# Pacing of the input-statistics job over the first projections, and scheduling priority of the FFN input transposes

A Trainium2 kernel in Tile, reviewed for correctness before it was run.

## The reference

~~~python
import math
import jax, jax.numpy as jnp
from jax import lax
import numpy as np
D_MODEL = 2048
BATCH = 1
SEQ = 256
DEPTH = 1
MLA_HEADS = 8
Q_LORA = 512
KV_LORA = 512
QK_NOPE = 128
QK_ROPE = 64
V_DIM = 128
ROPE_THETA = 10000.0
Q_BLOCK = 128
DIL_HEADS = 8
DIL_DIM = 128
DIL_PATTERNS = ((128, 1), (512, 4), (2048, 16))
DIL_BLOCK = 64
N_BRANCH = 2
D_FF = -(-8 * D_MODEL // (3 * 256)) * 256
RMS_EPS = 1e-6
NEG_INF = -1e30
D_IN = Q_LORA + KV_LORA + QK_ROPE + 3 * DIL_HEADS * DIL_DIM + N_BRANCH * D_MODEL
kernel_name = "hybrid_mla_dilated_gated_encoder"
def rms_norm(x, g):
    xf = x.astype(jnp.float32)
    y = xf * lax.rsqrt(jnp.mean(xf * xf, axis=-1, keepdims=True) + RMS_EPS)
    return (y * g.astype(jnp.float32)).astype(x.dtype)
def rope_tables(seq):
    inv = ROPE_THETA ** (-jnp.arange(0, QK_ROPE, 2, dtype=jnp.float32) / QK_ROPE)
    ang = jnp.arange(seq, dtype=jnp.float32)[:, None] * inv[None, :]
    return jnp.cos(ang), jnp.sin(ang)
def apply_rope(x, cos, sin):
    x1, x2 = jnp.split(x, 2, axis=-1)
    c = cos.astype(x.dtype)
    s = sin.astype(x.dtype)
    return jnp.concatenate([x1 * c - x2 * s, x1 * s + x2 * c], axis=-1)
def alibi_slopes(n_heads):
    return jnp.power(2.0, -8.0 * jnp.arange(1, n_heads + 1, dtype=jnp.float32) / n_heads)
def mla_attention(q_nope, q_rope, k_nope, k_rope, v):
    B, S, H, _ = q_nope.shape
    nq = S // Q_BLOCK
    scale = (QK_NOPE + QK_ROPE) ** -0.5
    def to_blocks(t):
        return jnp.moveaxis(t.reshape(B, nq, Q_BLOCK, *t.shape[2:]), 1, 0)
    def attend(blk):
        qn, qr = blk
        s = (jnp.einsum('bqhd,bkhd->bhqk', qn, k_nope, preferred_element_type=jnp.float32)
             + jnp.einsum('bqhd,bkd->bhqk', qr, k_rope, preferred_element_type=jnp.float32)) * scale
        p = jax.nn.softmax(s, axis=-1).astype(v.dtype)
        return jnp.einsum('bhqk,bkhd->bqhd', p, v)
    o = lax.map(attend, (to_blocks(q_nope), to_blocks(q_rope)))
    return jnp.moveaxis(o, 0, 1).reshape(B, S, H, v.shape[-1])
def strided_band_attention(q, k, v, slopes, n_side, dil):
    B, S, H, D = q.shape
    L = S // dil
    nb = -(-L // DIL_BLOCK)
    Lp = nb * DIL_BLOCK
    def to_sub(t):
        return t.reshape(B, L, dil, H, D).transpose(0, 2, 1, 3, 4)
    qs = jnp.pad(to_sub(q), ((0, 0), (0, 0), (0, Lp - L), (0, 0), (0, 0)))
    qs = qs.reshape(B, dil, nb, DIL_BLOCK, H, D)
    def windows(t):
        tp = jnp.pad(to_sub(t), ((0, 0), (0, 0), (DIL_BLOCK, DIL_BLOCK + Lp - L), (0, 0), (0, 0)))
        tb = tp.reshape(B, dil, nb + 2, DIL_BLOCK, H, D)
        return jnp.concatenate([tb[:, :, :-2], tb[:, :, 1:-1], tb[:, :, 2:]], axis=3)
    kw = windows(k)
    vw = windows(v)
    qi = jnp.arange(DIL_BLOCK)[:, None]
    kj = jnp.arange(3 * DIL_BLOCK)[None, :]
    delta = kj - DIL_BLOCK - qi
    kpos = (jnp.arange(nb)[:, None] - 1) * DIL_BLOCK + jnp.arange(3 * DIL_BLOCK)[None, :]
    valid = (jnp.abs(delta) <= n_side)[None] & ((kpos >= 0) & (kpos < L))[:, None, :]
    bias = -slopes[:, None, None] * (dil * jnp.abs(delta)).astype(jnp.float32)[None]
    s = jnp.einsum('bcnqhd,bcnkhd->bcnhqk', qs, kw, preferred_element_type=jnp.float32) * (D ** -0.5)
    s = jnp.where(valid[:, None], s + bias, NEG_INF)
    m = jnp.max(s, axis=-1, keepdims=True)
    p = jnp.exp(s - m)
    l = jnp.sum(p, axis=-1)
    o = jnp.einsum('bcnhqk,bcnkhd->bcnqhd', p.astype(v.dtype), vw).astype(jnp.float32)
    o = o / jnp.swapaxes(l, -1, -2)[..., None]
    lse = jnp.swapaxes(m[..., 0] + jnp.log(l), -1, -2)
    o = o.reshape(B, dil, Lp, H, D)[:, :, :L].transpose(0, 2, 1, 3, 4).reshape(B, S, H, D)
    lse = lse.reshape(B, dil, Lp, H)[:, :, :L].transpose(0, 2, 1, 3).reshape(B, S, H)
    return o, lse
def dilated_attention(q, k, v):
    slopes = alibi_slopes(q.shape[2])
    outs, lses = [], []
    for window, dil in DIL_PATTERNS:
        o, lse = strided_band_attention(q, k, v, slopes, window // (2 * dil), dil)
        outs.append(o)
        lses.append(lse)
    w = jax.nn.softmax(jnp.stack(lses), axis=0)
    o = sum(w[g][..., None] * outs[g] for g in range(len(DIL_PATTERNS)))
    return o.astype(v.dtype)
def hybrid_layer(x, cos, sin, g_mix, w_in, b_gate, g_cq, w_uq, g_ckv, w_ukv,
                 g_q_nope, g_q_rope, g_k_nope, g_k_rope, g_q_dil, g_k_dil,
                 w_o_mla, w_o_dil, w_o, g_ffn, w_gate_up, w_down):
    B, S, _ = x.shape
    h = rms_norm(x, g_mix)
    proj = h @ w_in
    dh = DIL_HEADS * DIL_DIM
    cuts = np.cumsum([Q_LORA, KV_LORA, QK_ROPE, dh, dh, dh]).tolist()
    c_q, c_kv, k_r, q_d, k_d, v_d, gate = jnp.split(proj, cuts, axis=-1)
    q = (rms_norm(c_q, g_cq) @ w_uq).reshape(B, S, MLA_HEADS, QK_NOPE + QK_ROPE)
    q_nope, q_rope = jnp.split(q, [QK_NOPE], axis=-1)
    q_nope = rms_norm(q_nope, g_q_nope)
    q_rope = apply_rope(rms_norm(q_rope, g_q_rope), cos[:, None, :], sin[:, None, :])
    kv = (rms_norm(c_kv, g_ckv) @ w_ukv).reshape(B, S, MLA_HEADS, QK_NOPE + V_DIM)
    k_nope, v_a = jnp.split(kv, [QK_NOPE], axis=-1)
    k_nope = rms_norm(k_nope, g_k_nope)
    k_rope = apply_rope(rms_norm(k_r, g_k_rope), cos, sin)
    o_a = mla_attention(q_nope, q_rope, k_nope, k_rope, v_a)
    y_a = o_a.reshape(B, S, MLA_HEADS * V_DIM) @ w_o_mla
    qd = rms_norm(q_d.reshape(B, S, DIL_HEADS, DIL_DIM), g_q_dil)
    kd = rms_norm(k_d.reshape(B, S, DIL_HEADS, DIL_DIM), g_k_dil)
    vd = v_d.reshape(B, S, DIL_HEADS, DIL_DIM)
    o_b = dilated_attention(qd, kd, vd)
    y_b = o_b.reshape(B, S, dh) @ w_o_dil
    g = jax.nn.sigmoid((gate + b_gate).astype(jnp.float32)).astype(x.dtype)
    g = g.reshape(B, S, N_BRANCH, D_MODEL)
    x = x + (g[:, :, 0] * y_a + g[:, :, 1] * y_b) @ w_o
    gt, up = jnp.split(rms_norm(x, g_ffn) @ w_gate_up, 2, axis=-1)
    return x + (jax.nn.silu(gt) * up) @ w_down
def setup_inputs(seed: int = 0) -> dict:
    key = jax.random.key(seed)
    ks = jax.random.split(key, 22)
    def dense(k, fan_in, fan_out):
        return jax.random.normal(k, (DEPTH, fan_in, fan_out), jnp.float32) * fan_in ** -0.5
    def gain(k, n):
        return 1.0 + 0.05 * jax.random.normal(k, (DEPTH, n), jnp.float32)
    return {
        "x": jax.random.normal(ks[0], (BATCH, SEQ, D_MODEL), jnp.float32),
        "g_mix": gain(ks[1], D_MODEL),
        "w_in": dense(ks[2], D_MODEL, D_IN),
        "b_gate": 0.02 * jax.random.normal(ks[3], (DEPTH, N_BRANCH * D_MODEL), jnp.float32),
        "g_cq": gain(ks[4], Q_LORA),
        "w_uq": dense(ks[5], Q_LORA, MLA_HEADS * (QK_NOPE + QK_ROPE)),
        "g_ckv": gain(ks[6], KV_LORA),
        "w_ukv": dense(ks[7], KV_LORA, MLA_HEADS * (QK_NOPE + V_DIM)),
        "g_q_nope": gain(ks[8], QK_NOPE),
        "g_q_rope": gain(ks[9], QK_ROPE),
        "g_k_nope": gain(ks[10], QK_NOPE),
        "g_k_rope": gain(ks[11], QK_ROPE),
        "g_q_dil": gain(ks[12], DIL_DIM),
        "g_k_dil": gain(ks[13], DIL_DIM),
        "w_o_mla": dense(ks[14], MLA_HEADS * V_DIM, D_MODEL),
        "w_o_dil": dense(ks[15], DIL_HEADS * DIL_DIM, D_MODEL),
        "w_o": dense(ks[16], D_MODEL, D_MODEL),
        "g_ffn": gain(ks[17], D_MODEL),
        "w_gate_up": dense(ks[18], D_MODEL, 2 * D_FF),
        "w_down": dense(ks[19], D_FF, D_MODEL),
    }
def reference(x, g_mix, w_in, b_gate, g_cq, w_uq, g_ckv, w_ukv,
              g_q_nope, g_q_rope, g_k_nope, g_k_rope, g_q_dil, g_k_dil,
              w_o_mla, w_o_dil, w_o, g_ffn, w_gate_up, w_down):
    cos, sin = rope_tables(x.shape[1])
    for i in range(DEPTH):
        x = hybrid_layer(x, cos, sin, g_mix[i], w_in[i], b_gate[i], g_cq[i], w_uq[i],
                         g_ckv[i], w_ukv[i], g_q_nope[i], g_q_rope[i], g_k_nope[i],
                         g_k_rope[i], g_q_dil[i], g_k_dil[i], w_o_mla[i], w_o_dil[i],
                         w_o[i], g_ffn[i], w_gate_up[i], w_down[i])
    return x
_drawn_inputs = setup_inputs
def setup_inputs(seed=0):
    import zlib
    import numpy as np
    out = dict(_drawn_inputs(seed))
    spreads = {}
    factors = {'g_mix': 3.71,
     'b_gate': 8.0,
     'g_cq': 8.0,
     'g_ckv': 8.0,
     'g_q_nope': 8.0,
     'g_q_rope': 8.0,
     'g_k_nope': 8.0,
     'g_k_rope': 8.0,
     'g_q_dil': 8.0,
     'g_k_dil': 8.0,
     'g_ffn': 7.393}
    for name, (base, spread) in spreads.items():
        noise = np.random.default_rng([zlib.crc32(name.encode()), seed]).standard_normal(out[name].shape)
        drawn = base * np.exp(spread * noise) if base else spread * noise
        out[name] = __import__('jax').numpy.asarray(drawn.astype(out[name].dtype))
    for name, factor in factors.items():
        out[name] = (out[name] * factor).astype(out[name].dtype)
    return out
~~~

## The kernel before

This version read memory that it had not written, or went out of bounds:

~~~text
RuntimeError: Attempt to read data for sbuf tensor xn2_91 (id: 14) accessed memory that's partially uninitialized
~~~

~~~python
import math
from collections import deque
from contextlib import ExitStack
import numpy as np
import concourse.bass as bass
import concourse.tile as tile
from concourse import mybir
from concourse._compat import with_exitstack
from concourse.masks import make_identity
F32 = mybir.dt.float32
F32R = mybir.dt.float32r
AF = mybir.ActivationFunctionType
ALU = mybir.AluOpType
AX = mybir.AxisListType
PSUM = bass.MemoryType.PSUM
P = 128
S = 256
NT = S // P
DM = 2048
KD = DM // P
QL = 512
KVL = 512
H = 8
NOPE = 128
ROPE = 64
DFF = 5632
EPS = 1e-6
NEG = -1e30
PATTERNS = ((128, 1), (512, 4), (2048, 16))
MLA_SCALE = (NOPE + ROPE) ** -0.5
DIL_SCALE = 128 ** -0.5
OFF_B = QL + KVL
OFF_GATE = OFF_B + ROPE + 3 * H * 128
CK = 4
AHEAD = 2
PARTS = ((0, 3), (3, 5), (5, 7), (7, 9), (9, 11))
PRIO = 200
NPAIR = KD // 2
FAST = (2, 4, 6)
FAST_1 = FAST
EITHER = tuple(sorted(set(FAST) | set(FAST_1)))
class Job:
    def __init__(self, gen, after=()):
        self.gen, self.after, self.ready, self.done = gen, tuple(after), 0, False
    def runnable(self, step):
        return not self.done and self.ready <= step and all(a.done for a in self.after)
    def advance(self, step):
        try:
            gap = next(self.gen)
            self.ready = step + gap
        except StopIteration:
            self.done = True
    def finish(self, step):
        for a in self.after:
            a.finish(step)
        while not self.done:
            self.advance(step)
class Group:
    def __init__(self, w, c0, n, ks, lhs, evac, needs=None, sizes=None, fast=FAST):
        self.w, self.c0, self.n, self.ks = w, c0, n, ks
        self.lhs, self.evac, self.needs = lhs, evac, needs or {}
        self.sizes, self.fast = sizes, fast
class Quad:
    def __init__(self, group, i):
        self.group, self.i, self.fast = group, i, i in group.fast
        plain = [k for k in range(NPAIR) if k not in group.fast]
        self.first, self.last = i == plain[0], i == plain[-1]
        self.first_fast, self.last_fast = i == group.fast[0], i == group.fast[-1]
class Flag:
    def __init__(self):
        self.done = False
    def finish(self, step):
        assert self.done
    def advance(self, step):
        pass
@with_exitstack
def layer_kernel(ctx: ExitStack, tc: tile.TileContext, a: dict, out: bass.AP):
    nc = tc.nc
    cp = ctx.enter_context(tc.tile_pool(name="cp", bufs=1))
    tp = ctx.enter_context(tc.tile_pool(name="tp", bufs=28))
    xp = ctx.enter_context(tc.tile_pool(name="xp", bufs=3))
    wp = ctx.enter_context(tc.tile_pool(name="wp", bufs=6))
    sp = ctx.enter_context(tc.tile_pool(name="sp", bufs=4))
    psm = ctx.enter_context(tc.tile_pool(name="psm", bufs=2, space=PSUM))
    pss = ctx.enter_context(tc.tile_pool(name="pss", bufs=2, space=PSUM))
    in_order = ctx.enter_context(ExitStack())
    in_order.enter_context(tc.manual_schedule())
    def t4(shape, name, dt=F32):
        return tp.tile(shape, dt, name=name, tag="t4")
    def small(shape, name):
        return cp.tile(shape, F32, name=name)
    def w8(name):
        return wp.tile([P, 4, 512], F32R, name=name, tag="w8")
    held = {}
    spare = deque()
    def half_side(name):
        if not held:
            return side(name)[:, :512]
        spare.rotate(-1)
        return held["q"][spare[-1]]
    def hold_banks():
        for n in "AB":
            held[n] = psm.tile([P, NT, 512], F32, name=f"m{n}", tag="main")
        for n in "CD":
            held[n] = side(f"s{n}").rearrange("p (t n) -> p t n", t=NT)
        held["q"] = {m: held[n][:, i] for n, ms in (("A", (1, 6)), ("B", (7, 5)), ("C", (3, 2)), ("D", (4, 0)))
                     for i, m in enumerate(ms)}
        spare.extend((1, 6, 7, 5))
    def side(name):
        return pss.tile([P, 1024], F32, name=name, tag="side")
    def f32(ap):
        return ap.bitcast(F32)
    xd = a["x"][0].rearrange("(t p) d -> p t d", p=P)
    od = out[0].rearrange("(t p) d -> p t d", p=P)
    W = {n: a[n][0] for n in ("w_in", "w_uq", "w_ukv", "w_o_mla", "w_o_dil", "w_o", "w_gate_up", "w_down")}
    ident = small([P, P], "ident")
    make_identity(nc, ident)
    mhalf = small([P, 32], "mhalf")
    nc.gpsimd.memset(mhalf, -0.5)
    rows = [("g_cq", 4), ("g_ckv", 4), ("g_q_nope", 1), ("g_k_nope", 1), ("g_q_dil", 1), ("g_k_dil", 1), ("g_ffn", KD)]
    nrow = sum(n for _, n in rows)
    gmix_rows, grow = small([KD, P], "gmix_rows"), small([nrow, P], "grow")
    gmix, gcol = small([P, KD], "gmix"), small([P, nrow + 2], "gcol")
    gat, r0 = {}, 0
    for name, n in rows:
        gat[name] = r0
        r0 += n
    def load_rows():
        for name, n in rows:
            nc.gpsimd.dma_start(grow[gat[name]:gat[name] + n, :], a[name][0].rearrange("(k p) -> k p", p=P))
    xn = [t4([P, NT, 512], f"xn{c}") for c in range(4)]
    def load_x(lo, hi):
        nc.sync.dma_start(xn[lo // 512][:, :, lo % 512:(hi - 1) % 512 + 1], xd[:, :, lo:hi])
    nc.sync.dma_start(gmix_rows, a["g_mix"][0].rearrange("(k p) -> k p", p=P))
    load_x(0, 128)
    pg = side("pg")
    nc.tensor.transpose(pg[:, :KD], gmix_rows, ident[:KD, :KD])
    nc.scalar.copy(gmix, pg[:, :KD])
    gqk_mla, gqk_dil = gcol[:, nrow:nrow + 1], gcol[:, nrow + 1:nrow + 2]
    def job_gains():
        pg = side("pg2")
        nc.tensor.transpose(pg[:, :nrow], grow, ident[:nrow, :nrow])
        nc.scalar.copy(gcol[:, :nrow], pg[:, :nrow])
        nc.vector.tensor_mul(gqk_mla, gain("g_q_nope", 0), gain("g_k_nope", 0))
        nc.vector.tensor_mul(gqk_dil, gain("g_q_dil", 0), gain("g_k_dil", 0))
        return
        yield
    gains = Job(job_gains())
    def gain(name, k):
        if name == "g_mix":
            return gmix[:, k:k + 1]
        i = gat[name] + k
        return gcol[:, i:i + 1]
    def rstd_of(ss, d, name):
        n = math.prod(ss.shape[1:])
        v = small(list(ss.shape), name + "_v")
        r = small(list(ss.shape), name)
        nc.gpsimd.tensor_scalar(v, ss, 1.0 / d, EPS, op0=ALU.mult, op1=ALU.add)
        flat = (lambda z: z) if len(ss.shape) == 2 else (lambda z: z.rearrange("p a b -> p (a b)"))
        nc.gpsimd.tensor_tensor(flat(r), flat(v), mhalf[:, :n], op=ALU.pow)
        return r
    def split_evac(*parts):
        for hi, lo, ps, scale in parts:
            if scale is None:
                nc.scalar.copy(hi, ps)
            else:
                nc.scalar.activation(hi, ps, AF.Copy, scale=scale)
        for hi, lo, ps, scale in parts:
            if scale is None:
                nc.vector.tensor_sub(lo, ps, f32(hi))
            else:
                nc.vector.scalar_tensor_tensor(lo, ps, scale, f32(hi), op0=ALU.mult, op1=ALU.subtract)
    def split_pair(h, l, x):
        nc.scalar.copy(h, x)
        nc.vector.tensor_sub(l, x, f32(h))
    class Act:
        def __init__(self, name, nk):
            self.name, self.nk = name, nk
            self.h, self.l = {}, {}
        def tiles(self, q):
            if q not in self.h:
                self.h[q] = t4([P, 4, S], f"{self.name}h{q}", F32R)
                self.l[q] = t4([P, 4, S], f"{self.name}l{q}", F32R)
            return self.h[q], self.l[q]
        def __call__(self, k):
            return self.h[k // 4][:, k % 4, :], self.l[k // 4][:, k % 4, :]
    def transpose_in(act, k0, nk, src, gname=None):
        ps = side(f"tr_{act.name}{k0}").rearrange("p (k s) -> p k s", s=S)
        for k in range(nk):
            for t in range(NT):
                nc.tensor.transpose(ps[:, k, t * P:(t + 1) * P], src(t, k0 + k), ident)
        h, l = act.tiles(k0 // 4)
        o = k0 % 4
        if gname is None:
            split_evac((h[:, o:o + nk], l[:, o:o + nk], ps[:, :nk], None))
        else:
            split_evac(*((h[:, o + k], l[:, o + k], ps[:, k], gain(gname, k0 + k)) for k in range(nk)))
    xT = Act("xT", KD)
    def job_x(k0, nk):
        transpose_in(xT, k0, nk, lambda t, k: xn[k // 4][:, t, (k % 4) * P:(k % 4 + 1) * P], "g_mix")
        return
        yield
    xjobs, xjob_of = [], {}
    for k, nk in [(0, 1), (1, 1)] + [(k, 2) for k in range(2, KD, 2)]:
        xjobs.append(Job(job_x(k, nk)))
        for i in range(nk):
            xjob_of[k + i] = xjobs[-1]
    ssx = small([P, NT, 4], "ssx")
    st = {}
    def job_xstat():
        for c in range(4):
            sq = t4([P, NT, 512], f"sqx{c}")
            for t in range(NT):
                nc.scalar.activation(sq[:, t], xn[c][:, t], AF.Square, accum_out=ssx[:, t, c:c + 1])
            yield 2
        s2 = small([P, NT], "ssx2")
        nc.vector.tensor_reduce(s2, ssx, axis=AX.X, op=ALU.add)
        st["x"] = rstd_of(s2, DM, "rx")
    xstat = Job(job_xstat())
    jobs = deque()
    limited = deque()
    cT, latjob = {"cq": Act("cqT", 4), "ckv": Act("ckvT", 4)}, {}
    def job_lat(which, ps):
        c = t4([P, NT, 512], which)
        ss = small([P, NT], "ss" + which)
        sq = t4([P, NT, 512], "sq" + which)
        for t in range(NT):
            nc.vector.tensor_scalar_mul(c[:, t], ps[:, t], st["x"][:, t:t + 1])
            nc.scalar.activation(sq[:, t], c[:, t], AF.Square, accum_out=ss[:, t:t + 1])
        st[which] = rstd_of(ss, 512, "r" + which)
        yield 3
        transpose_in(cT[which], 0, 2, lambda t, k: c[:, t, k * P:(k + 1) * P], "g_" + which)
        yield 1
        transpose_in(cT[which], 2, 2, lambda t, k: c[:, t, k * P:(k + 1) * P], "g_" + which)
    def evac_lat(which):
        def evac(ps, step):
            latjob[which] = Job(job_lat(which, ps), [xstat, gains])
            latjob[which].ready = step
            jobs.append(latjob[which])
        return evac
    pb = {}
    segs = (("kr", 0, ROPE), ("qd", ROPE, 1024), ("kd", ROPE + 1024, 1024), ("vd", ROPE + 2048, 1024))
    def seg_tile(n):
        if n not in pb:
            if n == "kr":
                st["kr_tile"] = small([P, NT, ROPE], "kr")
                pb[n] = [st["kr_tile"][:, t] for t in range(NT)]
            elif n == "vd":
                pb[n] = [[t4([P, 1024], f"{n}{t}{c}", F32R) for c in "hl"] for t in range(NT)]
            else:
                pb[n] = [t4([P, 1024], f"{n}{t}") for t in range(NT)]
        return pb[n]
    bdone = {}
    def evac_b(j):
        lo, hi = 448 * j, 448 * (j + 1)
        def evac(ps, step):
            for n, o, w in segs:
                b, e = max(lo, o), min(hi, o + w)
                if b < e:
                    dst = seg_tile(n)
                    rs = [(ps[:, t, b - lo:e - lo], st["x"][:, t:t + 1]) for t in range(NT)]
                    if n == "vd":
                        split_evac(*((dst[t][0][:, b - o:e - o], dst[t][1][:, b - o:e - o], *rs[t]) for t in range(NT)))
                    else:
                        for t, (src, r) in enumerate(rs):
                            nc.scalar.activation(dst[t][:, b - o:e - o], src, AF.Copy, scale=r)
                    if e == o + w:
                        bdone[n].done = True
        return evac
    for n in ("kr", "qd", "kd", "vd"):
        bdone[n] = Flag()
    mla = {}
    def evac_uq(p):
        def evac(ps, step):
            mla["qk", p] = t4([P, 2, NT, 2, NOPE], f"qk{p}")
            mla["r", p] = t4([P, 4, NT, 2, ROPE], f"aux{p}")
            v = ps[:, :, :384].rearrange("p t (h d) -> p t h d", h=2)
            for t in range(NT):
                r = st["cq"][:, t:t + 1]
                nc.scalar.activation(mla["qk", p][:, 0, t], v[:, t, :, :NOPE], AF.Copy, scale=r)
                nc.vector.tensor_scalar_mul(mla["r", p][:, 0, t], v[:, t, :, NOPE:], r)
        return evac
    def evac_ukv(p):
        def evac(ps, step):
            mla["v", p] = t4([P, 2, NT, 2, 128], f"v{p}", F32R)
            v = ps.rearrange("p t (h d) -> p t h d", h=2)
            rs = [st["ckv"][:, t:t + 1] for t in range(NT)]
            for t in range(NT):
                nc.scalar.activation(mla["qk", p][:, 1, t], v[:, t, :, :NOPE], AF.Copy, scale=rs[t])
            split_evac(*((mla["v", p][:, 0, t], mla["v", p][:, 1, t], v[:, t, :, NOPE:], rs[t]) for t in range(NT)))
            attn["mla", p].ready = step + 1
            limited.append(attn["mla", p])
        return evac
    cosd = small([P, NT, ROPE], "cosd")
    sind = small([P, NT, ROPE], "sind")
    gr = small([P, 2, ROPE], "gr")
    rt = small([P, 4, NT, ROPE], "rt")
    tab = {}
    def load_late():
        nc.sync.dma_start(cosd, a["cosd"].rearrange("(t p) d -> p t d", p=P))
        nc.sync.dma_start(sind, a["sind"].rearrange("(t p) d -> p t d", p=P))
        for i, n in enumerate(("g_q_rope", "g_k_rope")):
            src = a[n][0]
            nc.sync.dma_start(gr[:, i, :], bass.AP(tensor=src.tensor, offset=src.offset, ap=[[0, P], [1, ROPE]]))
            for m, tb in enumerate((cosd, sind)):
                nc.vector.tensor_mul(rt[:, 2 * i + m], tb, gr[:, i, None, :].to_broadcast([P, NT, ROPE]))
    def rope(x, A, B, nh, i):
        c = rt[:, 2 * i, :, None, :].to_broadcast([P, NT, nh, ROPE])
        s = rt[:, 2 * i + 1, :, None, :].to_broadcast([P, NT, nh, ROPE])
        nc.vector.tensor_mul(A, x, c)
        nc.vector.tensor_mul(B, x, s)
        h = ROPE // 2
        nc.vector.tensor_sub(x[..., :h], A[..., :h], B[..., h:])
        nc.vector.tensor_add(x[..., h:], B[..., :h], A[..., h:])
    krT = {}
    def job_prep_kr():
        kr = st["kr_tile"]
        ss = small([P, NT], "ss_kr")
        sq = small([P, NT, ROPE], "sq_kr")
        for t in range(NT):
            nc.scalar.activation(sq[:, t], kr[:, t], AF.Square, accum_out=ss[:, t:t + 1])
        r = rstd_of(ss, ROPE, "r_kr")
        yield 2
        aux = t4([P, 4, NT, 2, ROPE], "auxk")
        x = aux[:, 0, :, :1]
        for t in range(NT):
            nc.vector.tensor_scalar_mul(x[:, t, 0], kr[:, t], r[:, t:t + 1])
        rope(x, aux[:, 1, :, :1], aux[:, 2, :, :1], 1, 1)
        km = t4([P, NT, 2, 128], "krm")
        nc.gpsimd.memset(km, 0.0)
        nc.vector.tensor_copy(km[:, :, 0, :ROPE], x[:, :, 0])
        nc.vector.tensor_copy(km[:, :, 1, ROPE:], x[:, :, 0])
        yield 2
        ps = side("krps").rearrange("p (v s) -> p v s", s=S)
        for v in range(2):
            for t in range(NT):
                nc.tensor.transpose(ps[:, v, t * P:(t + 1) * P], km[:, t, v], ident)
        krT["h"] = cp.tile([P, 2, S], F32R, name="krTh")
        krT["l"] = cp.tile([P, 2, S], F32R, name="krTl")
        split_evac((krT["h"], krT["l"], ps[:, :2], None))
    prep = {"kr": Job(job_prep_kr(), [bdone["kr"]])}
    oT = {"mla": Act("oaT", H), "dil": Act("obT", H)}
    def mm3(ps, ah, al, bh, bl, first, last):
        nc.tensor.matmul(ps, ah, bh, start=first, stop=False)
        nc.tensor.matmul(ps, ah, bl, start=False, stop=False)
        nc.tensor.matmul(ps, al, bh, start=False, stop=last)
    def job_attn(kind, p):
        h0 = 2 * p
        nm = f"{kind}{p}"
        if kind == "mla":
            qk, aux = mla["qk", p], mla["r", p]
            ss, v, r = (small([P, 12], f"{nm}{c}") for c in ("ss", "vv", "rr"))
            sq = t4([P, 2, NT, 2, NOPE], nm + "sq")
            for c in range(2):
                nc.scalar.activation(sq[:, c], qk[:, c], AF.Square)
            nc.scalar.activation(aux[:, 1], aux[:, 0], AF.Square)
            nc.vector.tensor_reduce(ss[:, :8], sq.rearrange("p c t h d -> p (c t h) d"), axis=AX.X, op=ALU.add)
            nc.vector.tensor_reduce(ss[:, 8:], aux[:, 1].rearrange("p t h d -> p (t h) d"), axis=AX.X, op=ALU.add)
            for b, e, d in ((0, 8, NOPE), (8, 12, ROPE)):
                nc.gpsimd.tensor_scalar(v[:, b:e], ss[:, b:e], 1.0 / d, EPS, op0=ALU.mult, op1=ALU.add)
            nc.gpsimd.tensor_tensor(r, v, mhalf[:, :12], op=ALU.pow)
            yield 2
            z = qk.rearrange("p c t h d -> p (c t h) d")
            nc.vector.tensor_mul(z, z, r[:, :8, None].to_broadcast([P, 8, NOPE]))
            z = aux[:, 0].rearrange("p t h d -> p (t h) d")
            nc.vector.tensor_mul(z, z, r[:, 8:, None].to_broadcast([P, 4, ROPE]))
            rope(aux[:, 0], aux[:, 1], aux[:, 2], 2, 0)
            yield 2
            q, k = ([qk[:, c, t] for t in range(NT)] for c in range(2))
            g, sc = gqk_mla, MLA_SCALE
            vh, vl = ([mla["v", p][:, c, t] for t in range(NT)] for c in range(2))
        else:
            q, k = ([z.rearrange("p (h d) -> p h d", h=H)[:, h0:h0 + 2] for z in pb[n]] for n in ("qd", "kd"))
            vh, vl = ([pb["vd"][t][c].rearrange("p (h d) -> p h d", h=H)[:, h0:h0 + 2] for t in range(NT)]
                      for c in range(2))
            g = gqk_dil
        ps = side(nm + "qk").rearrange("p (c h s) -> p c h s", c=2, h=2)
        for c, z in enumerate((q, k)):
            for e in range(2):
                for t in range(NT):
                    nc.tensor.transpose(ps[:, c, e, t * P:(t + 1) * P], z[t][:, e], ident)
        qh, ql = t4([P, 2, 2, S], nm + "qkh", F32R), t4([P, 2, 2, S], nm + "qkl", F32R)
        split_evac((qh[:, 0], ql[:, 0], ps[:, 0], g), (qh[:, 1], ql[:, 1], ps[:, 1], None))
        yield 1
        if kind == "mla":
            pr = side(nm + "r")
            for t in range(NT):
                nc.tensor.transpose(pr[:, t * P:(t + 1) * P], aux[:, 0, t].rearrange("p h d -> p (h d)"), ident)
            rhl = sp.tile([P, 2, S], F32R, name=nm + "rhl", tag="rhl", bufs=2)
            split_evac((rhl[:, 0], rhl[:, 1], pr[:, :S], None))
        else:
            A = t4([P, 2, NT, S], nm + "A")
            for e in range(2):
                slope = 2.0 ** (-8.0 * (h0 + e + 1) / H)
                nc.vector.scalar_tensor_tensor(A[:, e], tab["t"][:, 0], -slope, tab["t"][:, 1],
                                               op0=ALU.mult, op1=ALU.add)
        yield 1
        ps = side(nm + "s").rearrange("p (h t s) -> p h t s", h=2, t=NT)
        for e in range(2):
            for t in range(NT):
                s = slice(t * P, (t + 1) * P)
                mm3(ps[:, e, t], qh[:, 0, e, s], ql[:, 0, e, s], qh[:, 1, e], ql[:, 1, e], True, kind != "mla")
                if kind == "mla":
                    mm3(ps[:, e, t], rhl[:, 0, s], rhl[:, 1, s], krT["h"][:, e], krT["l"][:, e], False, True)
        pr = t4([P, 4, S], nm + "p")
        sv = ps.rearrange("p h t s -> p (h t) s")
        mx = sp.tile([P, 4, 4], F32, name=nm + "mx", tag="mx")
        if kind == "mla":
            src, esc = sv, sc
        else:
            for e in range(2):
                for t in range(NT):
                    nc.vector.scalar_tensor_tensor(pr[:, 2 * e + t], sv[:, 2 * e + t], st["rqd"][:, t, h0 + e:h0 + e + 1],
                                                   A[:, e, t], op0=ALU.mult, op1=ALU.add)
            src, esc = pr, 1.0
        nc.vector.tensor_reduce(mx[:, 0], src, axis=AX.X, op=ALU.max)
        nc.vector.tensor_scalar_mul(mx[:, 1], mx[:, 0], -esc)
        yield 1
        for i in range(4):
            nc.scalar.activation(pr[:, i], src[:, i], AF.Exp, bias=mx[:, 1, i:i + 1], scale=esc,
                                 accum_out=mx[:, 2, i:i + 1])
        yield 1
        nc.vector.reciprocal(mx[:, 3], mx[:, 2])
        nc.vector.tensor_mul(pr, pr, mx[:, 3, :, None].to_broadcast([P, 4, S]))
        yield 2
        ps = side(nm + "pt").rearrange("p (h c s) -> p h c s", h=2, c=2)
        for e in range(2):
            for c in range(2):
                for t in range(NT):
                    nc.tensor.transpose(ps[:, e, c, t * P:(t + 1) * P], pr[:, 2 * e + t, c * P:(c + 1) * P], ident)
        th, tl = t4([P, 2, 2, S], nm + "th", F32R), t4([P, 2, 2, S], nm + "tl", F32R)
        split_evac((th, tl, ps, None))
        yield 2
        ps = side(nm + "o").rearrange("p (h s) -> p h s", s=S)
        for e in range(2):
            for c in range(2):
                mm3(ps[:, e], vh[c][:, e], vl[c][:, e], th[:, e, c], tl[:, e, c], c == 0, c == 1)
        oh, ol = oT[kind].tiles(p // 2)
        o = (p % 2) * 2
        split_evac((oh[:, o:o + 2], ol[:, o:o + 2], ps[:, :2], None))
    def job_prep_dil(n):
        z = [t.rearrange("p (h d) -> p h d", h=H) for t in pb[n]]
        ss = small([P, NT, H], "ss_" + n)
        for t in range(NT):
            sq = t4([P, H, 128], f"sq_{n}{t}")
            nc.scalar.activation(sq, z[t], AF.Square)
            nc.vector.tensor_reduce(ss[:, t], sq, axis=AX.X, op=ALU.add)
            yield 1
        r = rstd_of(ss, 128, "r_" + n)
        yield 2
        if n == "qd":
            st["rqd"] = small([P, NT, H], "rqd")
            nc.vector.tensor_scalar_mul(st["rqd"], r, DIL_SCALE)
        else:
            for t in range(NT):
                nc.vector.tensor_mul(z[t], z[t], r[:, t, :, None].to_broadcast([P, H, 128]))
                yield 1
    for n in ("qd", "kd"):
        prep[n] = Job(job_prep_dil(n), [bdone[n]])
    attn = {}
    for p in range(4):
        attn["mla", p] = Job(job_attn("mla", p), [prep["kr"], gains])
        attn["dil", p] = Job(job_attn("dil", p), [prep["qd"], prep["kd"], bdone["vd"]])
    g0, tj, mT, gbias = {}, {}, Act("mT", KD), {}
    mjobs = {}
    def load_bias(c):
        b = sp.tile([P, 512], F32, name=f"bias{c}", tag="bias", bufs=2)
        src = a["b_gate"][0]
        nc.sync.dma_start(b, bass.AP(tensor=src.tensor, offset=src.offset + c * 512, ap=[[0, P], [1, 512]]))
        gbias[c] = b
    def gate_evac(ps, c, name):
        z = t4([P, NT, 512], name)
        for t in range(NT):
            nc.vector.scalar_tensor_tensor(z[:, t], ps[:, t], st["x"][:, t:t + 1], gbias[c], op0=ALU.mult, op1=ALU.add)
        return z
    def evac_g0(j):
        def evac(ps, step):
            g0[j] = gate_evac(ps, j, f"g0_{j}")
        return evac
    def evac_ya(j):
        def evac(ps, step):
            nc.scalar.activation(g0[j], g0[j], AF.Sigmoid)
            nc.vector.tensor_mul(g0[j], ps, g0[j])
        return evac
    def evac_g1(j):
        def evac(ps, step):
            tj[j] = gate_evac(ps, 4 + j, f"g1_{j}")
            nc.scalar.activation(tj[j], tj[j], AF.Sigmoid)
        return evac
    def evac_yb(j):
        def evac(ps, step):
            nc.vector.tensor_mul(tj[j], ps, tj[j])
            nc.vector.tensor_add(tj[j], tj[j], g0[j])
            def job():
                transpose_in(mT, 4 * j, 4, lambda t, k: tj[j][:, t, (k % 4) * P:(k % 4 + 1) * P])
                return
                yield
            mjobs[j] = Job(job())
            mjobs[j].ready = step + 2
            jobs.append(mjobs[j])
        return evac
    x1, hP, hjobs, xres = {}, {}, {}, {}
    ss2 = small([P, NT, 4], "ss2")
    def load_xres(j):
        xres[j] = t4([P, NT, 512], f"xres{j}")
        nc.sync.dma_start(xres[j], xd[:, :, j * 512:(j + 1) * 512])
    hq = {}
    def job_h(i):
        ps = half_side(f"tr_h{i}").rearrange("p (k s) -> p k s", s=S)
        for k in range(2):
            f = 2 * i + k
            for t in range(NT):
                nc.tensor.transpose(ps[:, k, t * P:(t + 1) * P], x1[f // 4][:, t, (f % 4) * P:(f % 4 + 1) * P], ident)
        g = [gain("g_ffn", 2 * i + k) for k in range(2)]
        if i not in EITHER:
            hP[i] = t4([P, 2, 2, S], f"hP{i}", F32R)
            split_evac(*((hP[i][:, 0, k], hP[i][:, 1, k], ps[:, k], g[k]) for k in range(2)))
        else:
            v, l, h = (t4([P, 8, P], f"{n}{i}", d) for n, d in (("hs", F32), ("hsl", F32R), ("hsh", F32R)))
            nc.scalar.activation(v[:, 0:8:7], ps[:, 0].rearrange("p (t s) -> p t s", t=NT), AF.Copy, scale=g[0])
            nc.scalar.activation(v[:, 1:3], ps[:, 1].rearrange("p (t s) -> p t s", t=NT), AF.Copy, scale=g[1])
            nc.vector.tensor_sub(v[:, 3], v[:, 7], v[:, 2])
            nc.vector.tensor_sub(v[:, 4], v[:, 7], v[:, 0])
            nc.vector.tensor_sub(v[:, 5], v[:, 0], v[:, 3])
            nc.vector.tensor_sub(v[:, 6], v[:, 1], v[:, 5])
            split_pair(h, l, v)
            hq[i] = (h, l)
        return
        yield
    def evac_wo(j):
        def evac(ps, step):
            x1[j] = t4([P, NT, 512], f"x1_{j}")
            nc.vector.tensor_add(x1[j], ps, xres[j])
            sq = t4([P, NT, 512], f"sq1_{j}")
            for t in range(NT):
                nc.scalar.activation(sq[:, t], x1[j][:, t], AF.Square, accum_out=ss2[:, t, j:j + 1])
            for i in (2 * j, 2 * j + 1):
                hjobs[i] = Job(job_h(i))
                hjobs[i].ready = step + 2
                jobs.append(hjobs[i])
            if j == 3:
                s = small([P, NT], "ss2s")
                nc.vector.tensor_reduce(s, ss2, axis=AX.X, op=ALU.add)
                st["2"] = rstd_of(s, DM, "r2")
        return evac
    sg, hidT, djobs = {}, {}, {}
    def evac_fast(q):
        bank, z, u = held["q"], t4([P, NT, 512], f"z{q.group.c0}"), t4([P, NT, 512], f"u{q.group.c0}")
        add, sub = nc.vector.tensor_add, nc.vector.tensor_sub
        with tc.high_priority(offset=PRIO):
            nc.scalar.copy(u[:, 0], bank[1])
            sub(z[:, 0], bank[6], u[:, 0])
            add(u[:, 1], bank[7], z[:, 0])
            add(z[:, 1], bank[5], u[:, 1])
            add(z[:, 0], bank[5], z[:, 0])
        q.group.zu = z, u
    def evac_pair(half, i, last):
        def evac(zu, step):
            q = held["q"]
            z, u = zu
            add, sub = nc.vector.tensor_add, nc.vector.tensor_sub
            with tc.high_priority(offset=PRIO):
                add(z[:, 1], q[0], z[:, 1])
                add(z[:, 0], q[3], z[:, 0])
                add(u[:, 0], q[2], u[:, 0])
                sub(u[:, 1], q[4], u[:, 1])
            r = st["2"]
            for t in range(NT):
                nc.scalar.activation(z[:, t], z[:, t], AF.Silu, scale=r[:, t:t + 1])
            for t in range(NT):
                nc.vector.scalar_tensor_tensor(z[:, t], u[:, t], r[:, t:t + 1], z[:, t], op0=ALU.mult, op1=ALU.mult)
            def job():
                ps = held["D" if last else "A"].rearrange("p t (k s) -> p (t k) s", s=S)
                for k in range(4):
                    for t in range(NT):
                        nc.tensor.transpose(ps[:, k, t * P:(t + 1) * P], z[:, t, k * P:(k + 1) * P], ident)
                h, l = hidT[half].tiles(i)
                split_evac((h, l, ps, None))
                return
                yield
            djobs[half, i] = Job(job())
            djobs[half, i].ready = step + 2
            jobs.append(djobs[half, i])
        return evac
    def evac_down(half, j):
        def evac(ps, step):
            nc.vector.tensor_add(x1[j], ps, x1[j])
            if half == len(PARTS) - 1:
                nc.sync.dma_start(od[:, :, j * 512:(j + 1) * 512], x1[j])
        return evac
    def evac_last(ps, t):
        for c in range(t + 1):
            w = 512 // (t + 1)
            s = slice(w * c, w * (c + 1))
            nc.vector.tensor_add(x1[3][:, t, s], ps[:, s], x1[3][:, t, s])
            (nc.scalar if c else nc.sync).dma_start(od[:, t, 1536 + w * c:1536 + w * (c + 1)], x1[3][:, t, s])
    groups = []
    need_x = {k: (lambda k=k: [xjob_of[k]]) for k in range(KD)}
    def g_in(c0, n, evac, needs=None, sizes=None):
        groups.append(Group(W["w_in"], c0, n, range(KD), xT, evac, needs or need_x, sizes))
    def g_b(j):
        g_in(OFF_B + 448 * j, 448, evac_b(j))
    g_in(0, 512, evac_lat("cq"), sizes=[1, 1])
    g_in(512, 512, evac_lat("ckv"), sizes=[1, 1])
    g_b(0)
    for j in range(4):
        groups.append(Group(W["w_uq"], 384 * j, 384, range(4), cT["cq"], evac_uq(j), {0: lambda: [latjob["cq"]]}))
        groups.append(Group(W["w_ukv"], 512 * j, 512, range(4), cT["ckv"], evac_ukv(j), {0: lambda: [latjob["ckv"]]}))
        g_b(j + 1)
    g_b(5)
    g_b(6)
    for j in range(4):
        g_in(OFF_GATE + 512 * j, 512, evac_g0(j))
    def out_mla(j):
        groups.append(Group(W["w_o_mla"], 512 * j, 512, range(H), oT["mla"], evac_ya(j),
                            {k: (lambda k=k: [attn["mla", k // 2]]) for k in range(H)}))
    def out_dil(j):
        groups.append(Group(W["w_o_dil"], 512 * j, 512, range(H), oT["dil"], evac_yb(j),
                            {k: (lambda k=k: [attn["dil", k // 2]]) for k in range(H)}))
    for j in range(4):
        out_mla(j)
        g_in(OFF_GATE + 2048 + 512 * j, 512, evac_g1(j))
        if j:
            out_dil(j - 1)
    out_dil(3)
    for j in range(4):
        groups.append(Group(W["w_o"], 512 * j, 512, range(KD), mT, evac_wo(j),
                            {k: (lambda k=k: [mjobs[k // 4]]) for k in range(KD)}))
    ffn_at = len(groups)
    for half, (j0, j1) in enumerate(PARTS):
        js = range(j0, j1)
        hidT[half] = Act(f"hid{half}", 4 * len(js))
        for i, j in enumerate(js):
            needs = {k: (lambda k=k: [hjobs[k]]) for k in range(NPAIR)}
            fast = FAST_1 if half and not i else FAST
            needs[2] = lambda: list(hjobs.values())
            if i:
                needs[2] = lambda half=half, i=i: [djobs[half, i - 1]]
            groups.append(Group(W["w_gate_up"], 512 * j, 1024, range(NPAIR), None, evac_pair(half, i, i == len(js) - 1), needs, None, fast))
        for j in range(4):
            wd = W["w_down"][js[0] * 512:(js[-1] + 1) * 512]
            groups.append(Group(wd, 512 * j, 512, range(4 * len(js)), hidT[half], evac_down(half, j),
                                {k: (lambda k=k, half=half: [djobs[half, k // 4]]) for k in range(4 * len(js))}))
    chunks, steps = [], []
    def add_chunk(gi, ks, q=None):
        g = groups[gi]
        c = len(chunks)
        chunks.append((g, gi, ks, q))
        if q:
            steps.append((c, ks, ks[0] == g.ks[0], ks[-1] == g.ks[-1]))
            return
        for o in range(0, len(ks), 2):
            sub = ks[o:o + 2]
            steps.append((c, sub, sub[0] == g.ks[0], sub[-1] == g.ks[-1]))
    def chunk_ks(g, gi):
        ks, sizes, r = list(g.ks), list(g.sizes or []), []
        while ks:
            n = sizes.pop(0) if sizes else CK if gi >= ffn_at else CK // 2
            r.append(ks[:n])
            ks = ks[n:]
        return r
    gi = 0
    while gi < len(groups):
        g = groups[gi]
        if g.n == 1024:
            for i in g.ks:
                add_chunk(gi, [i], Quad(g, i))
        elif gi >= ffn_at:
            for two in (gi, gi + 2):
                for a_, b_ in zip(chunk_ks(groups[two], two), chunk_ks(groups[two + 1], two)):
                    if two + 2 == len(groups):
                        continue
                    add_chunk(two, a_)
                    add_chunk(two + 1, b_)
            if two + 2 == len(groups):
                for e in (two, two + 1):
                    for ks in chunk_ks(groups[e], e):
                        add_chunk(e, ks)
            gi += 3
        elif gi == 0:
            for a_, b_ in zip(chunk_ks(g, 0), chunk_ks(groups[1], 1)):
                add_chunk(0, a_)
                add_chunk(1, b_)
            gi = 1
        else:
            for ks in chunk_ks(g, gi):
                add_chunk(gi, ks)
        gi += 1
    xt, parts, raws, gps = {}, {}, {}, {}
    first_step = {}
    for i, (c, _, _, _) in enumerate(steps):
        first_step.setdefault(chunks[c][1], i)
    early = {}
    def load(c):
        g, gi, ks, q = chunks[c]
        t = xt[c] = xp.tile([P, 4, 512], F32, name=f"x{c}", tag="x")
        if q:
            for kk in range(2):
                if q.fast and kk == 0:
                    for n in range(2):
                        src = g.w[2 * q.i * P:(2 * q.i + 1) * P, n * DFF + g.c0:n * DFF + g.c0 + 512]
                        nc.sync.dma_start(t[:, 1 - n], src)
                    continue
                src = g.w[(2 * q.i + kk) * P:(2 * q.i + kk + 1) * P].rearrange("p (n f) -> p n f", n=2)
                nc.sync.dma_start(t[:, 2 * kk:2 * kk + 2], src[:, :, g.c0:g.c0 + 512])
            return
        if gi == 0 and c:
            load_x(ks[0] * P, (ks[-1] + 1) * P)
            if ks[-1] == KD - 1:
                load_rows()
        for o in range(0, len(ks), 2):
            sub = ks[o:o + 2]
            src = g.w[sub[0] * P:(sub[-1] + 1) * P, g.c0:g.c0 + g.n]
            nc.sync.dma_start(t[:, o:o + len(sub), :g.n], src.rearrange("(k p) n -> p k n", p=P))
    def split_fast(c):
        x = xt[c]
        rh, rl, r = (t4([P, 2, 512], f"{n}{c}", F32R) for n in ("rh", "rl", "r"))
        split_pair(rh, rl, x[:, 2:4])
        split_pair(r[:, 0], r[:, 1], x[:, 0])
        add = nc.vector.tensor_add
        add(x[:, :2], x[:, 1:2].to_broadcast([P, 2, 512]), x[:, 0:3:2])
        add(x[:, 2], x[:, 0], x[:, 2])
        add(x[:, 3], x[:, 2], x[:, 3])
        raws[c] = {1: (r[:, 0], r[:, 1]), 3: (rh[:, 0], rl[:, 0]), 2: (rh[:, 1], rl[:, 1])}
    def split(c):
        g, gi, ks, q = chunks[c]
        if q and q.fast and c not in raws:
            split_fast(c)
        t = xt.pop(c)
        h = w8(f"wh{c}")
        h, l = (h, w8(f"wl{c}")) if gi >= ffn_at else (h[:, :2], h[:, 2:])
        s = (slice(None), slice(0, 4 if q else len(ks)), slice(0, 512 if q else g.n))
        split_pair(h[s], l[s], t[s])
        if q and q.fast:
            parts[c] = raws.pop(c) | {m: (h[:, n], l[:, n]) for n, m in enumerate((5, 7, 6, 4))}
        else:
            parts[c] = (h, l)
    def needs_of(i):
        c, ks, _, _ = steps[i]
        g = chunks[c][0]
        return [j for k in ks if k in g.needs for j in g.needs[k]()]
    FACTOR = {1: 0, 2: 1, 4: 2, 5: 3, 7: 4, 6: 5, 3: 6}
    BLOCK = {(0, 0): 0, (0, 1): 7, (1, 0): 1, (1, 1): 2}
    PLAIN = {(0, 0): 3, (0, 1): 2, (1, 0): 0, (1, 1): 4}
    def products_quad(c):
        q = chunks[c][3]
        bank, w = held["q"], parts.pop(c)
        if not q.fast:
            h, l = w
            def factors(kk, t):
                if q.i in EITHER:
                    return (z[:, BLOCK[kk, t]] for z in hq[q.i])
                return (hP[q.i][:, e, kk, t * P:(t + 1) * P] for e in range(2))
            for t, n in ((1, 0), (0, 0), (0, 1), (1, 1)):
                m = PLAIN[t, n]
                for kk in range(2):
                    mm3(bank[m], *factors(kk, t), h[:, 2 * kk + n], l[:, 2 * kk + n],
                        q.first and kk == 0, q.last and kk == 1)
        else:
            h, l = hq[q.i]
            for m in (1, 6, 7, 5, 3, 2, 4):
                f = FACTOR[m]
                mm3(bank[m], h[:, f], l[:, f], *w[m], q.first_fast and m in (1, 5, 6, 7), q.last_fast and m in (1, 5, 6, 7))
        if q.last_fast:
            evac_fast(q)
        return getattr(q.group, "zu", None)
    DOWN = "ABCA"
    def products(i):
        c, ks, first, last = steps[i]
        g, gi, allks, q = chunks[c]
        if q:
            return products_quad(c)
        final = gi == len(groups) - 1
        if first and gi < ffn_at:
            ps = psm.tile([P, NT, 512], F32, name=f"g{gi}", tag="main")
            gps[gi] = [ps, ps[:, 0], ps[:, 1]]
        elif first:
            ps = held[DOWN[g.c0 // 512]]
            gps[gi] = [ps, ps[:, 0], ps[:, 1]]
        ps = gps[gi]
        h, l = parts[c]
        if ks[-1] == allks[-1]:
            del parts[c]
        def products_of(t, k):
            ah, al = g.lhs(k)
            n, s = k - allks[0], slice(t * P, (t + 1) * P)
            mm3(ps[1 + t][:, :g.n], ah[:, s], al[:, s], h[:, n, :g.n], l[:, n, :g.n], k == g.ks[0], k == g.ks[-1])
        if final and last:
            for t in range(NT):
                for k in ks:
                    products_of(t, k)
                evac_last(ps[1 + t], t)
        else:
            for k in ks:
                for t in range(NT):
                    products_of(t, k)
        return ps[0]
    names = [g.evac.__qualname__ for g in groups]
    def gidx(fn_name, nth=0):
        return [i for i, n in enumerate(names) if f".{fn_name}." in n][nth]
    def at(gi, fn, ahead=8):
        early.setdefault(max(0, first_step[gi] - ahead), []).append(fn)
    at(gidx("evac_b"), load_late)
    def load_tab():
        tab["t"] = t4([P, 2, NT, S], "tab").rearrange("p c t s -> p c (t s)")
        nc.sync.dma_start(tab["t"].rearrange("p c (t s) -> p c t s", t=NT),
                          a["tab"].rearrange("c (t p) s -> p c t s", p=P))
    at(gidx("evac_b", 5), load_tab)
    for j in range(4):
        at(gidx("evac_g0", j), lambda j=j: load_bias(j))
        at(gidx("evac_g1", j), lambda j=j: load_bias(4 + j))
        at(gidx("evac_wo", j), lambda j=j: load_xres(j))
    after_evac = {}
    after_evac[gidx("evac_b", 0)] = lambda: jobs.append(prep["kr"])
    after_evac[gidx("evac_b", 6)] = lambda: limited.extend(attn["dil", p] for p in range(4))
    n = len(chunks)
    ahead = {"load": 0, "split": 0}
    def loads(to):
        while ahead["load"] < min(to, n):
            load(ahead["load"])
            ahead["load"] += 1
    def splits(to):
        while ahead["split"] < min(to, n):
            c = ahead["split"]
            loads(c + 1)
            if c + 1 < n and chunks[c + 1][3] and chunks[c + 1][3].fast and c + 1 not in raws:
                loads(c + 2)
                split_fast(c + 1)
            split(c)
            ahead["split"] += 1
    loads(3)
    xjobs[0].finish(0)
    splits(2)
    jobs.extend((gains, xstat))
    gains.ready = 8
    xstat.ready = 2
    for i, (c, ks, first, last) in enumerate(steps):
        g, gi, allks, q = chunks[c]
        if first and gi == ffn_at - 2:
            in_order.close()
        for fn in early.get(i, ()):
            fn()
        if ks[0] == allks[0]:
            loads(c + AHEAD + 2)
        if i + 1 < len(steps) and gi < 2:
            for j in needs_of(i + 1):
                j.finish(i)
        for j in needs_of(i):
            j.finish(i)
        if ks[0] == allks[0]:
            ahead_of = c + AHEAD + 1 + (gi < ffn_at - 1)
            splits(ahead_of)
            loads(ahead_of + 2)
        if gi == ffn_at and not held:
            hold_banks()
        ps = products(i)
        if last and gi < len(groups) - 1:
            g.evac(ps, i)
            if gi in after_evac:
                after_evac[gi]()
            for nme in ("qd", "kd"):
                if bdone[nme].done and prep[nme] not in jobs and not prep[nme].done and nme not in st:
                    st[nme] = True
                    jobs.append(prep[nme])
        ran = 0
        while jobs and jobs[0].done:
            jobs.popleft()
        for j in list(jobs):
            if ran < 1 and j.runnable(i):
                j.advance(i)
                ran += 1
        while limited and limited[0].done:
            limited.popleft()
        for j in list(limited)[:2]:
            if ran < 1 and j.runnable(i):
                j.advance(i)
                ran += 1
    assert not any(not j.done for j in jobs) and not limited
_INS = ["x", "g_mix", "w_in", "b_gate", "g_cq", "w_uq", "g_ckv", "w_ukv", "g_q_nope", "g_q_rope", "g_k_nope",
        "g_k_rope", "g_q_dil", "g_k_dil", "w_o_mla", "w_o_dil", "w_o", "g_ffn", "w_gate_up", "w_down"]
def _tables():
    f = np.float32
    inv = np.power(f(10000.0), -np.arange(0, ROPE, 2, dtype=f) / f(ROPE)).astype(f)
    ang = np.arange(S, dtype=f)[:, None] * inv[None, :]
    cos, sin = np.cos(ang).astype(f), np.sin(ang).astype(f)
    d = np.abs(np.arange(S)[:, None] - np.arange(S)[None, :])
    count = np.zeros((S, S), np.int64)
    for window, dil in PATTERNS:
        count += (d % dil == 0) & (d // dil <= window // (2 * dil))
    logc = np.where(count > 0, np.log(np.maximum(count, 1).astype(np.float64)), NEG).astype(f)
    return {
        "cosd": np.concatenate([cos, cos], 1),
        "sind": np.concatenate([sin, sin], 1),
        "tab": np.stack([d.astype(f), logc]),
    }
def kernel(**inputs):
    import concourse.bacc as _bacc
    from concourse.bass_utils import run_bass_kernel_spmd as _run
    nc = _bacc.Bacc("TRN2", target_bir_lowering=False, num_devices=1)
    arrays, args = {}, {}
    given = {n: np.ascontiguousarray(inputs[n]) for n in _INS} | _tables()
    for name, arr in given.items():
        arrays[f"in_{name}_dram"] = arr
        args[name] = nc.dram_tensor(f"in_{name}_dram", arr.shape, mybir.dt.from_np(arr.dtype), kind="ExternalInput").ap()
    out = nc.dram_tensor("out_0_dram", (1, S, DM), F32, kind="ExternalOutput").ap()
    with tile.TileContext(nc) as tc:
        layer_kernel(tc, args, out)
    r = _run(nc, [arrays], core_ids=[0])
    return r.results[0]["out_0_dram"]
~~~

## The change

The row statistics of `x` are accumulated in four column blocks while the first two projection groups run, and `x` itself arrives in slices beside the weight loads. The change spaces those four blocks further apart, so that each square-and-accumulate comes after the DMA that fills its block. It also raises the priority of the later `job_h` transposes and their splits, so that the FFN's first products wait less for their normalised operands.

~~~diff
--- before.py
+++ after.py
@@ -211,9 +211,9 @@
         for c in range(4):
             sq = t4([P, NT, 512], f"sqx{c}")
             for t in range(NT):
                 nc.scalar.activation(sq[:, t], xn[c][:, t], AF.Square, accum_out=ssx[:, t, c:c + 1])
-            yield 2
+            yield 4
         s2 = small([P, NT], "ssx2")
         nc.vector.tensor_reduce(s2, ssx, axis=AX.X, op=ALU.add)
         st["x"] = rstd_of(s2, DM, "rx")
     xstat = Job(job_xstat())
@@ -505,27 +505,28 @@
         xres[j] = t4([P, NT, 512], f"xres{j}")
         nc.sync.dma_start(xres[j], xd[:, :, j * 512:(j + 1) * 512])
     hq = {}
     def job_h(i):
-        ps = half_side(f"tr_h{i}").rearrange("p (k s) -> p k s", s=S)
-        for k in range(2):
-            f = 2 * i + k
-            for t in range(NT):
-                nc.tensor.transpose(ps[:, k, t * P:(t + 1) * P], x1[f // 4][:, t, (f % 4) * P:(f % 4 + 1) * P], ident)
-        g = [gain("g_ffn", 2 * i + k) for k in range(2)]
-        if i not in EITHER:
-            hP[i] = t4([P, 2, 2, S], f"hP{i}", F32R)
-            split_evac(*((hP[i][:, 0, k], hP[i][:, 1, k], ps[:, k], g[k]) for k in range(2)))
-        else:
-            v, l, h = (t4([P, 8, P], f"{n}{i}", d) for n, d in (("hs", F32), ("hsl", F32R), ("hsh", F32R)))
-            nc.scalar.activation(v[:, 0:8:7], ps[:, 0].rearrange("p (t s) -> p t s", t=NT), AF.Copy, scale=g[0])
-            nc.scalar.activation(v[:, 1:3], ps[:, 1].rearrange("p (t s) -> p t s", t=NT), AF.Copy, scale=g[1])
-            nc.vector.tensor_sub(v[:, 3], v[:, 7], v[:, 2])
-            nc.vector.tensor_sub(v[:, 4], v[:, 7], v[:, 0])
-            nc.vector.tensor_sub(v[:, 5], v[:, 0], v[:, 3])
-            nc.vector.tensor_sub(v[:, 6], v[:, 1], v[:, 5])
-            split_pair(h, l, v)
-            hq[i] = (h, l)
+        with tc.high_priority(offset=PRIO if i >= 4 else 0):
+            ps = half_side(f"tr_h{i}").rearrange("p (k s) -> p k s", s=S)
+            for k in range(2):
+                f = 2 * i + k
+                for t in range(NT):
+                    nc.tensor.transpose(ps[:, k, t * P:(t + 1) * P], x1[f // 4][:, t, (f % 4) * P:(f % 4 + 1) * P], ident)
+            g = [gain("g_ffn", 2 * i + k) for k in range(2)]
+            if i not in EITHER:
+                hP[i] = t4([P, 2, 2, S], f"hP{i}", F32R)
+                split_evac(*((hP[i][:, 0, k], hP[i][:, 1, k], ps[:, k], g[k]) for k in range(2)))
+            else:
+                v, l, h = (t4([P, 8, P], f"{n}{i}", d) for n, d in (("hs", F32), ("hsl", F32R), ("hsh", F32R)))
+                nc.scalar.activation(v[:, 0:8:7], ps[:, 0].rearrange("p (t s) -> p t s", t=NT), AF.Copy, scale=g[0])
+                nc.scalar.activation(v[:, 1:3], ps[:, 1].rearrange("p (t s) -> p t s", t=NT), AF.Copy, scale=g[1])
+                nc.vector.tensor_sub(v[:, 3], v[:, 7], v[:, 2])
+                nc.vector.tensor_sub(v[:, 4], v[:, 7], v[:, 0])
+                nc.vector.tensor_sub(v[:, 5], v[:, 0], v[:, 3])
+                nc.vector.tensor_sub(v[:, 6], v[:, 1], v[:, 5])
+                split_pair(h, l, v)
+                hq[i] = (h, l)
         return
         yield
     def evac_wo(j):
         def evac(ps, step):
~~~

## The check

The check is the build for the chip, then a run in the instruction-level simulator with its race detector on. The run must end, and the outputs must be finite and agree with the reference within bounds. The ways it can end:

A. it passes
B. a data race: two accesses to the same memory (SBUF, PSUM or DRAM) that nothing orders, a PSUM bank conflict among them
C. a semaphore race: a wait that different increments can meet, or an increment or clear that is not ordered with a wait and can change what the wait sees
D. deadlock or hang: instructions wait on each other for ever, whether the build finds the cycle, the simulator stops, or the run times out
E. NaN or inf turns up in an output or on the way
F. wrong values: finite, but they differ from the reference by more than the check allows
G. a read of memory that was never written or still holds another tile's data, or an access out of bounds
H. the build refuses the kernel: no space, an operand or instruction that the hardware rules do not allow, or a check of the builder such as low-precision accumulation
I. the chip stops the program with an error

## The review, before the run

**Step numbering.** Groups 0 and 1 have `sizes=[1, 1]`, then `CK // 2` = 2 rows per chunk. Each therefore has nine chunks: k = 0, 1, 2-3, 4-5, … 14-15. They are interleaved, so even chunks belong to group 0, and step i equals chunk i for i < 18. Within step i, `loads(c + AHEAD + 2)`, `splits(c+4)` and `loads(ahead_of + 2)` leave chunks 0..i+5 loaded before any queued job advances.

**`xn` against `xstat`.** Apart from the direct `load_x(0, 128)` at the start, only group 0 chunks call `load_x`. Chunk 4 completes `xn0`, chunk 8 `xn1`, chunk 12 `xn2` and chunk 16 `xn3`.
- With `yield 2`, block 2 was read at step 6, when chunk 11 was the last one loaded. Half of `xn2` was missing, which matches the reported error.
- With `yield 4`, the blocks are read at steps 2, 6, 10 and 14, with chunks 7, 11, 15 and 19 loaded. All four reads are now covered.

**`grow` against `gains` (least trusted).** `grow` is written only by `load_rows()`. That is called only from `load` under `if gi == 0 and c:` and `if ks[-1] == KD - 1:`, which means chunk 16.
- Chunk 16 is first loaded when i + 6 ≥ 17, which is step 11.
- `gains.ready = 8` is unchanged, `gains` stands first in `jobs`, and it has no `after`. At step 8, `xstat` is waiting for step 10, so `gains` runs.
- At step 8 only chunks 0..13 are loaded. `nc.tensor.transpose(pg[:, :nrow], grow, ident[:nrow, :nrow])` is therefore traced three steps before the DMAs that fill `grow`.
- Dependencies follow traced order. The later DMAs become writes that wait for this read, so nothing makes the transpose wait for data.
- `grow` has its own single-buffer allocation, so its bytes have never been written. The simulator should refuse the read, as it did for `xn2`.
- The old version had the same order, but its `xn2` read at step 6 came first.

**PSUM `main` slots.** The last stage of `xstat` moves to step 18.
- `latjob["cq"]` depends on it, so that job reads group 0's bank at step 19 and the `ckv` job reads group 1's bank at step 20. Group 2's first matmul is traced at step 18 and needs a third `main` tile with `bufs=2`.
- The matmul therefore waits for vector work traced later. That vector work needs only `st["x"]` and splits whose `w8` slots come from chunk 16, so the dependencies form no cycle.
- A build that allocated strictly in global trace order would refuse this.
- The old version built although its `t4` demand in the ordered region seems to reach 29 against 28 slots. That is at step 103: 24 long-lived tiles, `th`/`tl` of one dilated job, `qkh`/`qkl` and `A` of the next. Waiting for a later-traced release therefore appears to be allowed.

**Checked and found safe.**
- `st["x"]` is set at step 18, before its first use in `job_lat` at step 19.
- `w8` holds four live chunks of six slots in the early groups. `xp` holds two or three of three.
- The `xT` transposes read slices of `xn` loaded several steps earlier.
- The `job_h` body is only re-indented under `high_priority`. Its operands, shapes and data dependencies are the same.
- In `job_h`, blocks 0, 7, 1 and 2 of `v` are written before the differences, which fill 3 to 6. All eight blocks are filled before `split_pair`.
- `half_side` after `hold_banks` hands out banks 1, 6, 7 and 5. The fast products first use these at quad 2, whose needs finish all `hjobs`.
- Numerics are untouched. The squares and the split-precision products are the same.

**Residual doubt.** The build could reject the new `main` ordering, or the raised priority could create a slot cycle in the FFN transition. Otherwise the first simulated failure is the `grow` read.

A 4%, B 1%, C 1%, D 11%, E 3%, F 2%, G 75%, H 2%, I 1%

Forecast: G

## The result

The version produced NaN or inf.

~~~text
NonfiniteError: pg2_307 has 3584 nan elements, 100%
~~~

## The repair

A later version passed the same check. Against the failing version:

~~~diff
--- before.py
+++ after.py
@@ -235,7 +235,8 @@
     def evac_lat(which):
         def evac(ps, step):
             latjob[which] = Job(job_lat(which, ps), [xstat, gains])
-            latjob[which].ready = step
+            xstat.finish(step)
+            latjob[which].advance(step)
             jobs.append(latjob[which])
         return evac
     pb = {}
@@ -833,7 +834,7 @@
     xjobs[0].finish(0)
     splits(2)
     jobs.extend((gains, xstat))
-    gains.ready = 8
+    gains.ready = 14
     xstat.ready = 2
     for i, (c, ks, first, last) in enumerate(steps):
         g, gi, allks, q = chunks[c]
~~~

## Which parts matter

Each of these was run through the same check:

- only the part of the repair at lines 238 to 238 (from `latjob[which].ready = step`) of the failing version: produced NaN or inf, as before
- only the part of the repair at lines 836 to 836 (from `gains.ready = 8`) of the failing version: passed the check

## Why

**The fault.** `job_gains` transposes `grow` before the kernel has issued any DMA that fills it. Four lines set this up:
- `grow` is written only by `load_rows()`.
- `load` calls it only under `if gi == 0 and c:` and `if ks[-1] == KD - 1:`.
- The job is released by `gains.ready = 8`.
- It reads with `nc.tensor.transpose(pg[:, :nrow], grow, ident[:nrow, :nrow])`.

**Counting it out.** Groups 0 and 1 have nine chunks each (k = 0, 1, then pairs), and they alternate. The last `x` slice of group 0 is therefore chunk 16, and step i works on chunk i.

Within step i, `loads(ahead_of + 2)` with `ahead_of = c + 4` loads up to chunk i + 5. Chunk 16 is first loaded at step 11, and `load_rows()` is traced there.

`gains` stands first in `jobs`, has no `after`, and runs at step 8, when only chunks 0 to 13 are loaded. The transpose is thus traced three steps before the DMAs. Dependencies follow code order, so those DMAs become later writes that wait for the read. Nothing makes the read wait for them.

**The message.** The rows add up to `nrow` = 4 + 4 + 1 + 1 + 1 + 1 + 16 = 28, and 128 × 28 = 3584. That is exactly the region `pg[:, :nrow]` of the tile named `pg2`. The whole of `grow` was still unwritten, the simulator fills such memory with NaN, and so every element of the transpose is NaN: "3584 nan elements, 100%".

The change did not create this order. The lines concerned are the same in the version before, which stopped first at `xn2`.

**The repair.** The runs of parts decide.
- `gains.ready = 14` alone passes. At step 14 the row DMAs have been in the code since step 11, so the transpose now depends on them. This is a cure, not a silenced check. It remains a fixed number with a margin of three steps. By the count, 11 would be enough (not run).
- The lines that replace `latjob[which].ready = step` alone leave the NaN. They act when a latent group is evacuated, at step 16 for the first, long after step 8. They have nothing to do with this fault.

The run with only `gains.ready = 14` keeps `yield 4` and the raised priority in `job_h`. That run shows both to be sound under this check. The failing run alone did not show that the `xn2` read was cured: with `yield 4` that block is read at step 10, after the fatal transpose.

**Not settled.** The evidence does not say why the `xn2` read was refused as "partially uninitialized" while this one was let through as NaN. `xn2` was half written and read by ScalarE; `grow` was wholly unwritten and read by TensorE. Either difference could be the reason.

## On a chip

Yes: the row DMAs come after the transpose in the code and wait for its read, so a chip would transpose whatever bytes lay in `grow` and use them as every gain except `g_mix` and the two rope gains, giving wrong outputs with no error needed. This rests on the code; what SBUF would hold there is not shown.

## The review in hindsight

The review named the cause, with the right lines and steps: `gains` at step 8, `load_rows()` at step 11, and later DMAs that merely wait for the read. It chose another letter, G instead of E.

The step that went wrong is "The simulator should refuse the read, as it did for `xn2`." It took one refusal as the rule for all unwritten reads. The earlier message says "partially uninitialized", and `xn2` at its read was half filled. `grow`, as the review itself says, had bytes that "have never been written". The two cases differ, and `grow`, filled with NaN and read by TensorE, could well come through and be caught as NaN in the transpose's result. The review gave that only 3%. Putting 28 × 128 beside the transpose would have shown that all of `pg[:, :nrow]` must be NaN if the read were let through.

Its doubt over the `main` PSUM ordering was closed by the run with only `gains.ready = 14`. That version leaves the last stage of `xstat` no earlier than step 18, and it built and passed.

## What to carry to other kernels

Where dependencies follow the order of the code, a read traced before its DMA does not wait for it; the DMA waits for the read. When one job on a step counter is re-timed because it read too early, count the load step for every other job released by a fixed number, since the first error can hide the next. An unwritten tile read by a TensorE transpose may show up as NaN where one read by ScalarE was refused, so expect either symptom from the same mistake.
